# A change to a kernel

A Trainium2 kernel in Tile. Each change is traced through the code before it is run; then its result is given, and at the end why.

## The inputs

From the reference program:

~~~python
D_MODEL = 1024
BATCH = 1
SEQ = 256
DEPTH = 2
BLOCK = 128
EPS = 1e-6
NEG = -1e30
MLA_HEADS = 8
MLA_Q_RANK = 256
MLA_KV_RANK = 128
MLA_NOPE = 64
MLA_ROPE = 32
MLA_V = 64
MLA_WIDTH = MLA_HEADS * MLA_V
ROPE_THETA = 10000.0
SWA_HEADS = 8
SWA_KV_HEADS = 2
SWA_GROUP = SWA_HEADS // SWA_KV_HEADS
SWA_HEAD_DIM = 64
SWA_WINDOW = 128
SWA_WIDTH = SWA_HEADS * SWA_HEAD_DIM
SWA_KV_WIDTH = SWA_KV_HEADS * SWA_HEAD_DIM
DIFF_HEADS = 4
DIFF_HEAD_DIM = 64
DIFF_WIDTH = DIFF_HEADS * 2 * DIFF_HEAD_DIM
REL_BUCKETS = 32
REL_MAX_DIST = 128
REL_HEADS = SWA_HEADS + DIFF_HEADS
N_BRANCH = 3
IN_SPLITS = (MLA_Q_RANK, MLA_KV_RANK, MLA_ROPE, MLA_WIDTH,
             SWA_WIDTH, SWA_KV_WIDTH, SWA_KV_WIDTH, SWA_WIDTH,
             DIFF_WIDTH, DIFF_WIDTH, DIFF_WIDTH, DIFF_WIDTH,
             N_BRANCH * D_MODEL)
IN_COLS = sum(IN_SPLITS)
N_EVEN = (DEPTH + 1) // 2
N_ODD = DEPTH // 2
LRU_WIDTH = D_MODEL // 2
LRU_BLOCKS = 8
LRU_BLOCK = LRU_WIDTH // LRU_BLOCKS
TOP_K = 2
def setup_inputs(seed=0):
    out = dict(first_inputs(seed))
    for name, value in second_inputs(seed + 1).items():
        if name != "x":
            out[name + "_2"] = value
    return out
def setup_inputs(seed=0):
    import zlib
    import numpy as np
    out = dict(_drawn_inputs(seed))
    spreads = {}
    factors = {'g_q': 4.65,
     'sink': 8.0,
     'norm_mix_2': 2.936,
     'norm_ffn_2': 2.77,
     'norm_final_2': 8.11,
     'ev_ga_b_2': 8.0,
     'ev_gx_b_2': 8.0,
     'ev_f_b_2': 15.131,
     'od_gate_b_2': 5.156,
     'od_head_norm_2': 4.667}
    for name, (base, spread) in spreads.items():
        noise = np.random.default_rng([zlib.crc32(name.encode()), seed]).standard_normal(out[name].shape)
        drawn = base * np.exp(spread * noise) if base else spread * noise
        out[name] = __import__('jax').numpy.asarray(drawn.astype(out[name].dtype))
    for name, factor in factors.items():
        out[name] = (out[name] * factor).astype(out[name].dtype)
    return out
~~~

## The kernel

This version passes the check below. Parts that the changes do not touch are left out, as marked.

~~~python
import math
from contextlib import ExitStack
import concourse.bass as bass
import concourse.tile as tile
from concourse import mybir
F32 = mybir.dt.float32
F32R = mybir.dt.float32r
U32 = mybir.dt.uint32
I32 = mybir.dt.int32
AF = mybir.ActivationFunctionType
OP = mybir.AluOpType
AX = mybir.AxisListType
PSUM = bass.MemoryType.PSUM
DRAM = bass.MemoryType.DRAM
EPS = 1e-6
NEG = -1e30
D = 1024
T = 2
# ... lines 19 to 23 left out
def _span(a, b):
    return list(range(a, b))
# ... lines 26 to 32 left out
def _ukv_cols(part):
    c = []
    for h in range(8):
        c += _span(h * 128 + part * 64, h * 128 + part * 64 + 64)
    return c
def layouts():
    L = {}
    def wide(key, idx, rows, c0, c1, n=512):
        return [((key, i), idx, rows, _span(c0 + i * n, min(c0 + i * n + n, c1)))
                for i in range(-(-(c1 - c0) // n))]
    def cut(key, idx, rows, cols, n):
        return [((key, i), idx, rows, cols[i * n:i * n + n]) for i in range(len(cols) // n)]
# ... lines 45 to 52 stand in the diff
        + cut((l, "qb"), (l,), R, _swa_q_cols(), 128)
        + cut((l, "kb"), (l,), R, _span(1440, 1568), 128)
        + cut((l, "vb"), (l,), R, _span(1568, 1696), 128)
        + wide((l, "zb"), (l,), R, 1696, 2208)
        + cut((l, "qc"), (l,), R, _span(2208, 2720), 128)
        + cut((l, "kc"), (l,), R, _span(2720, 3232), 128)
        + wide((l, "vc"), (l,), R, 3232, 3744)
        + wide((l, "zc"), (l,), R, 3744, 4256)
        + wide((l, "g"), (l,), R, 4256, 7328)))
    L["w_uq"] = two(lambda l: wide((l, "uq"), (l,), _span(0, 256), 0, 768, 384))
# ... lines 63 to 65 left out
        L[w] = two(lambda l: wide((l, "wo", b), (l,), _span(0, 512), 0, 1024))
# ... lines 67 to 89 left out
        at = 0
# ... lines 91 to 101 left out
CST = [("ident", 128), ("upper", 128), ("ones", 128), ("lower_s", 128), ("upper_s", 128),
       ("zeros", 128), ("causal", 128), ("iota", 128), ("chunk", 128), ("cos", 128), ("sin", 128), ("rev8", 16)]
def table(fields):
    at, out = 0, {}
# ... lines 106 to 136 left out
    cst = np.concatenate([c[n].astype(f) for n, _ in CST], 1)
# ... lines 138 to 143 left out
    hot = np.zeros((32, 512), f)
    hot[bucket, np.arange(511)] = 1
    far = np.zeros((12, 512), f)
# ... lines 147 to 202 left out
OFF = offsets()
# ... lines 204 to 206 left out
class Gen:
    def __init__(self, tc, A, ctx):
        self.tc, self.nc, self.A, self.ctx = tc, tc.nc, A, ctx
        nc = self.nc
        self.cp = ctx.enter_context(tc.tile_pool(name="keep", bufs=1))
        self.pp = ctx.enter_context(tc.tile_pool(name="ps", bufs=2, space=PSUM))
        cp = self.cp
        self.x = [cp.tile([128, D], F32, name="x%d" % t) for t in range(T)]
        self.cst = cp.tile([128, table(CST)[1]], F32, name="cst")
        self.cols = cp.tile([128, table(COLS)[1]], F32, name="cols")
# ... lines 217 to 228 stand in the diff
        self.xp = ctx.enter_context(tc.tile_pool(name="fm", bufs=1))
        self.sp = ctx.enter_context(tc.tile_pool(name="small", bufs=2))
# ... lines 231 to 236 stand in the diff
    def col(self, n, i=0, w=1):
        a = BF_COLS[n][0] + i
        return self.cols[:, a:a + w]
# ... lines 240 to 250 stand in the diff
        return self.pp.tile([128, 512], F32, name="sb", tag="sb", bufs=2)
    def mb(self):
        return self.pp.tile([128, 512], F32, name="mb", tag="mb", bufs=2)
    def fetch(self, src, n):
        i = self.fetched % sum(r[2] for r in self.rings)
        self.fetched += 1
        for pool, name, bufs in self.rings:
            if i < bufs:
                break
            i -= bufs
        r = pool.tile([128, self.unit], F32, name=name, tag=name, bufs=bufs)
        self.nc.sync.dma_start(r[:, :n], src)
        return r
    def split(self, raw, n):
        nc = self.nc
        h = self.wp.tile([128, self.unit], F32R, name="wh", tag="wh", bufs=self.nparts)
        lo = self.wp.tile([128, self.unit], F32R, name="wl", tag="wl", bufs=self.nparts)
# ... lines 268 to 270 left out
    def flat(self, w, at, per, n):
        a = self.A[w]
        return bass.AP(tensor=a.tensor, offset=a.offset + at, ap=[[per, 128], [1, n]])
    def part(self, w, key, k0, kk):
        at, nk, n = OFF[w, key]
        h, lo = self.split(self.fetch(self.flat(w, at + k0 * n, nk * n, kk * n), kk * n), kk * n)
# ... lines 277 to 280 left out
        mm(ps, ah, bh, start=start, stop=False)
        mm(ps, ah, bl, start=False, stop=False)
        mm(ps, al, bh, start=False, stop=stop)
    def ts(self, w, key, fm, ks=None, outs=None, first=True, last=True, t_outer=False):
        at, nk, n = OFF[w, key]
# ... lines 286 to 305 left out
    def ws(self, w, key, out, xh, xl, nk=8, cols=None, part=None):
        h, lo = part or self.part(w, key, 0, nk)
# ... lines 308 to 320 left out
    def rstd(self, sp, ss, scale, eps):
        v = sp.tile([128, ss.shape[1]], F32, name="var")
        self.nc.vector.tensor_scalar(v, ss, scale, eps, op0=OP.mult, op1=OP.add)
        return self.power(sp, v, [128, ss.shape[1]])
    def to_fm(self, src, nb, dh, dl, scale=None, b0=0):
        nc = self.nc
        for b in range(0, nb, 4):
            m = min(4, nb - b)
            ps = self.mb().rearrange("p (b c) -> p b c", c=128)
            for i in range(m):
                nc.tensor.transpose(ps[:, i, :], src[:, (b + i) * 128:(b + i + 1) * 128], self.ident)
            h, lo = dh[:, b0 + b:b0 + b + m, :], dl[:, b0 + b:b0 + b + m, :]
            if scale is None:
                nc.scalar.activation(h, ps[:, :m, :], AF.Copy)
                nc.vector.tensor_sub(lo, ps[:, :m, :], h.bitcast(F32))
            else:
                for i, j, s in scale(b, m):
                    nc.scalar.activation(h[:, i:j, :], ps[:, i:j, :], AF.Copy, scale=s)
                    nc.vector.scalar_tensor_tensor(lo[:, i:j, :], ps[:, i:j, :], s,
                                                   h[:, i:j, :].bitcast(F32),
                                                   op0=OP.mult, op1=OP.subtract)
    def new_fm(self):
# ... lines 343 to 370 stand in the diff
        self.ca = cp.tile([128, 8], F32, name="ca")
        c = self.col("c", 0, 8)
# ... lines 373 to 389 stand in the diff
        nc.scalar.dma_start(
            bass.AP(tensor=d.tensor, offset=d.offset,
                    ap=[[128 * (SKEW + 1), 12], [SKEW + 1, 128], [1, 512]]),
            tb[:, None, :].to_broadcast([12, 128, 512]))
    def bias(self, pool, h, t):
        b = pool.tile([128, 2, 256], F32, name="bias", bufs=3)
        d = self.skew
        self.nc.sync.dma_start(b, bass.AP(
# ... lines 398 to 432 stand in the diff
        nc.scalar.activation(s, ps, AF.Tanh, scale=0.5)
        nc.vector.scalar_tensor_tensor(s, s, 1.0, ps, op0=OP.add, op1=OP.mult)
        return s
    def exp_rows(self, p, src, nm, sums):
        for i in range(len(sums)):
            self.nc.scalar.activation(p[:, i, :], src[:, i, :], AF.Exp, bias=nm[:, i:i + 1],
                                      accum_out=sums[i])
    def p_fm(self, p, nh, nk=2):
        nc = self.nc
        ps = self.mb()[:, :nh * nk * 128].rearrange("p (h k q) -> p h k q", k=nk, q=128)
# ... lines 443 to 461 left out
    def mla_in(self, l):
        nc, ap = self.nc, self.ap
# ... lines 464 to 470 stand in the diff
            tok = slice(t * 128, t * 128 + 128)
            ss = self.sp.tile([128, 2], F32, name="ss")
            j = self.sp.tile([128, 512], F32, name="junk", bufs=1)
            nc.scalar.activation(j[:, :256], ps[:, :256], AF.Square, accum_out=ss[:, 0:1])
            nc.scalar.activation(j[:, 256:384], ps[:, 256:384], AF.Square, accum_out=ss[:, 1:2])
            v = self.sp.tile([128, 2], F32, name="var")
            nc.vector.tensor_scalar(v[:, 0:1], ss[:, 0:1], 1.0 / 256, EPS, op0=OP.mult, op1=OP.add)
            nc.vector.tensor_scalar(v[:, 1:2], ss[:, 1:2], 1.0 / 128, EPS, op0=OP.mult, op1=OP.add)
# ... lines 479 to 483 left out
            pt = self.mb().rearrange("p (b c) -> p b c", c=128)
# ... lines 485 to 495 left out
    def rope(self, dst, src, t, scaled, n):
        nc, ap = self.nc, self.ap
        ca, sa = self.c("cos"), self.c("sin")
# ... lines 499 to 501 left out
        def tab(x, i, j):
# ... lines 503 to 507 left out
    def mla_up(self, l):
        nc, mp, ap = self.nc, self.mp, self.ap
# ... lines 510 to 521 left out
        for t in range(T):
            qt = mp.tile([128, 8, 128], F32, name="qT", bufs=2)
            for g in range(2):
                pt = self.mb().rearrange("p (b c) -> p b c", c=128)
# ... lines 526 to 531 left out
        for b in range(2):
            ps = self.mm().rearrange("p (b c) -> p b c", c=256)
            for i in range(2):
                c = (2 * b + i) * 128
                self.ws(None, None, ps[:, i, :], kh, kl, 1, slice(c, c + 128), part)
            kt = self.kT[b].rearrange("p (b two) c -> p b two c", two=2)
            nc.scalar.activation(kt[0:64, :, 0, :], ps[0:64], AF.Copy)
# ... lines 539 to 543 left out
        for t in range(T):
            v = mp.tile([128, 512], F32, name="v", bufs=3)
# ... lines 546 to 553 stand in the diff
        oh, ol = self.branch_out()
        for t in range(T):
            sums = mp.tile([128, 8], F32, name="sums")
            op = self.mb()
            for hp in range(4):
                sp = self.sb().rearrange("p (i k) -> p i k", k=256)
                for i in range(2):
                    h = 2 * hp + i
                    nc.tensor.matmul(sp[:, i, :], self.qT[t][:96, h, :],
# ... lines 563 to 569 stand in the diff
                    h = 2 * hp + i
                    for k in range(2):
# ... lines 572 to 575 left out
            s = slice(t * 128, t * 128 + 128)
            self.to_fm(ob, 4, oh[:, :, s], ol[:, :, s])
        return oh, ol
    def silz(self, l, which):
        return [self.silu2(ps) for ps in self.ts("w_in", ((l, which), 0), self.fmx)]
    def heads_fm(self, w, key, nb, name, scale, bufs):
        out = self.mp.tile([128, nb, 256], F32, name=name, bufs=bufs)
        for b in range(0, nb, 2):
            m = min(2, nb - b)
            ps = self.mm().rearrange("p (b c) -> p b c", c=256)
            for i in range(m):
                self.ws(w, (key, b + i), ps[:, i, :], self.xh, self.xl)
            self.nc.scalar.activation(out[:, b:b + m, :], ps[:, :m, :], AF.Copy, scale=scale)
        return out
# ... lines 590 to 596 stand in the diff
            v = mp.tile([128, 512], F32, name="v", bufs=3)
            nc.scalar.activation(v[:, :128], outs[t], AF.Copy)
            self.v.append(v)
    def add_max(self, dst, ps, bias, first, m):
        self.nc.vector.tensor_tensor_reduce(dst, ps, bias, 1.0, first, OP.add, OP.max, m)
    def swa(self, l, sil):
        nc, mp = self.nc, self.mp
        sink = self.br("sink%d" % l)
        oh, ol = self.branch_out()
        for t in range(T):
# ... lines 607 to 609 left out
            op = self.mb()
            for j in range(2):
                for g in range(2):
# ... lines 613 to 619 stand in the diff
                                         self.qT[gs, 2 * j + i, t * 128:t * 128 + 128],
                                         self.kT[gs, 0, :], start=True, stop=True)
# ... lines 622 to 640 left out
            s = slice(t * 128, t * 128 + 128)
            self.to_fm(ob, 4, oh[:, :, s], ol[:, :, s])
        return oh, ol
# ... lines 644 to 650 stand in the diff
            v = mp.tile([128, 512], F32, name="v", bufs=3)
            nc.scalar.activation(v, outs[t], AF.Copy)
            self.v.append(v)
    def diff(self, l, sil):
        nc, mp = self.nc, self.mp
# ... lines 656 to 668 left out
        oh, ol = self.branch_out()
        for t in range(T):
            sums = mp.tile([128, 2, 4], F32, name="sumd")
            op = self.mb()
            for j in range(2):
                bias = self.bias(self.bp, 8 + 2 * j, t)
                ps, pc = [], []
                for c in range(2):
                    sp = self.sb().rearrange("p (i k) -> p i k", k=256)
                    cs = slice(c * 64, c * 64 + 64)
                    for i in range(2):
                        nc.tensor.matmul(sp[:, i, :], self.qT[cs, 2 * j + i, t * 128:t * 128 + 128],
# ... lines 681 to 687 stand in the diff
                    n = mp.tile([128, 2], F32, name="nm2", bufs=4)
                    nc.vector.tensor_scalar(n, m, -1.0, None, op0=OP.mult)
                    self.exp_rows(p, p, n, [sums[:, c, 2 * j + i:2 * j + i + 1] for i in range(2)])
                    pc.append(p)
                s0, s1 = (sums[:, c, 2 * j:2 * j + 2] for c in range(2))
                cf = mp.tile([128, 2], F32, name="cf")
                nc.vector.reciprocal(cf, s1)
# ... lines 695 to 705 left out
            ss = mp.tile([128, 4], F32, name="dss")
            for h in range(4):
                jt = self.sp.tile([128, 512], F32, name="junk", bufs=1)
                nc.scalar.activation(jt[:, :128], op[:, h * 128:h * 128 + 128], AF.Square,
                                     accum_out=ss[:, h:h + 1])
# ... lines 711 to 724 left out
        nc, fp = self.nc, self.fp
# ... lines 726 to 731 left out
    def join(self, l, b, o, gt):
        nc, fp = self.nc, self.fp
        oh, ol = o
        def fm(k, t):
            s = slice(t * 128, t * 128 + 128)
            return oh[:, k, s], ol[:, k, s]
        if b == 0:
            self.y = [fp.tile([128, D], F32, name="y", bufs=2) for _ in range(T)]
        for n in range(2):
            s = slice(n * 512, n * 512 + 512)
            outs = self.ts(("w_o_mla", "w_o_swa", "w_o_diff")[b], ((l, "wo", b), n), fm)
            for t in range(T):
                if b == 0:
# ... lines 745 to 779 stand in the diff
            en = ctx.enter_context
            dp = en(tc.tile_pool(name="dram", bufs=1, space=DRAM))
            self.np_ = en(tc.tile_pool(name="mod", bufs=1))
# ... lines 783 to 798 stand in the diff
                with tc.tile_pool(name="bias%d" % l, bufs=2) as self.bp:
                    self.swa_in(l)
                    gt = self.gates(l, 0)
# ... lines 802 to 819 stand in the diff
        nc = self.nc
        z, q, s = (pool.tile([128, w], F32, name=name + i) for i in "zqs")
        nc.vector.tensor_scalar(z, e, 2.0, None, op0=OP.add)
# ... lines 823 to 825 left out
        nc.vector.tensor_scalar(s, q, 2.0 / 17, 2.0 / 15, op0=OP.mult, op1=OP.add)
        for n in (13, 11, 9, 7, 5, 3, 1):
            nc.vector.tensor_mul(s, s, q)
            nc.vector.tensor_scalar(s, s, 2.0 / n, None, op0=OP.add)
# ... lines 830 to 846 left out
    def even(self):
        tc, nc, A = self.tc, self.nc, self.A
        with ExitStack() as ctx:
            en = ctx.enter_context
            self.mp = mp = en(tc.tile_pool(name="eat", bufs=2))
# ... lines 852 to 854 left out
            for n in ("ev_ga_w_2", "ev_gx_w_2"):
                w = fp.tile([128, 4, 128], F32, name=n)
                nc.gpsimd.memset(w, 0.0)
                for p in range(2):
                    nc.scalar.dma_start(w[p * 64:p * 64 + 64, :, p * 64:p * 64 + 64], bass.AP(
                        tensor=A[n].tensor, offset=A[n].offset + p * 4096,
                        ap=[[64, 64], [8192, 4], [1, 64]]))
                bd.append(w)
# ... lines 863 to 866 left out
            ls = self.soft_minus(fp, self.col("lam", 0, 4), 4, "sl")
# ... lines 868 to 874 stand in the diff
                ps = self.mm().rearrange("p (b c) -> p b c", c=256)
                for i in range(2):
                    self.ws("ev_w_in_2", ("xr", b + i), ps[:, i, :], self.xh, self.xl)
                nc.scalar.activation(xr[:, b:b + 2, 3:259], ps, AF.Copy)
            xc = fp.tile([128, 4, 256], F32, name="xc")
            for b in range(4):
                nc.vector.tensor_scalar(xc[:, b, :], xr[:, b, 0:256], self.col("conv_w", b),
                                        self.col("conv_b", b), op0=OP.mult, op1=OP.add)
# ... lines 883 to 893 left out
            th = []
# ... lines 895 to 953 left out
    def fox(self, lf, mh, ml):
        nc, mp = self.nc, self.mp
        a = BF_CST["ones"][0]
        ones_lower = self.cst[:, a:a + 256]
        a = BF_CST["zeros"][0]
        mask = self.cst[:, a:a + 256]
        for t in range(T):
            nk = t + 1
            w = nk * 128
            tok = slice(t * 128, t * 128 + 128)
            sums = mp.tile([128, 8], F32, name="sums")
            op = self.mb()
# ... lines 966 to 972 stand in the diff
                    hs = [2 * (b + i) + par for i in range(2)]
                    for i, h in enumerate(hs):
# ... lines 975 to 977 left out
                        nc.tensor.matmul(sp[:, i, :w], self.qT[ds, b + i, tok],
                                         self.kT[ds, b + i, :w], start=True, stop=False)
# ... lines 980 to 991 left out
                    for i, h in enumerate(hs):
                        for k in range(nk):
                            nc.tensor.matmul(op[:, h * 64:h * 64 + 64], pT[:, i, k, :],
                                             self.v[k][:, h * 64:h * 64 + 64],
                                             start=k == 0, stop=k == nk - 1)
            ob = self.finish(op, sums, None, 8)
            self.to_fm(ob, 4, mh[:, :, tok], ml[:, :, tok], b0=4)
    def ffn(self):
        tc, nc = self.tc, self.nc
        with ExitStack() as ctx:
            en = ctx.enter_context
            fp = en(tc.tile_pool(name="fmx", bufs=2))
# ... lines 1004 to 1010 stand in the diff
            for b in range(nb):
                ps = self.mm().rearrange("p (b c) -> p b c", c=256)
                self.ws("ev_ffn_w1_2", ("f1", b), ps[:, 0, :], self.xh, self.xl)
                self.ws("ev_ffn_w3_2", ("f3", b), ps[:, 1, :], self.xh, self.xl)
                u = fp.tile([128, 256], F32, name="fu")
                nc.scalar.activation(u, ps[:, 0, :], AF.Tanh, scale=0.5)
                nc.vector.scalar_tensor_tensor(u, u, 1.0, ps[:, 0, :], op0=OP.add, op1=OP.mult)
                nc.vector.tensor_mul(u, u, ps[:, 1, :])
                nc.scalar.activation(ah[:, b, :], u, AF.Copy, scale=0.5)
# ... lines 1020 to 1034 left out
    def odd(self):
        tc, nc, A = self.tc, self.nc, self.A
        with ExitStack() as ctx:
            en = ctx.enter_context
            self.mp = mp = en(tc.tile_pool(name="oat", bufs=2))
            fp = en(tc.tile_pool(name="omx", bufs=1))
            g = self.gain("norm_mix1")
            gw = fp.tile([16, 512], F32, name="gw")
            nc.scalar.dma_start(gw, A["od_gate_w2_2"])
# ... lines 1044 to 1047 left out
            nc.vector.tensor_copy(chunk, self.c("chunk"))
            hn = fp.tile([128, 8], F32, name="hn")
# ... lines 1050 to 1056 stand in the diff
                l = fp.tile([128, 16], F32, name="l", bufs=2)
                nc.vector.tensor_copy(l, ol[t])
                pt = self.mb()
                nc.tensor.transpose(pt[:16, :128], l, self.ident)
                nc.scalar.activation(lt[:, t * 128:t * 128 + 128], pt[:16, :128], AF.Copy)
# ... lines 1062 to 1076 left out
            def flat(x):
                return x.rearrange("p a b -> p (a b)")
# ... lines 1079 to 1154 left out
            for t in range(T):
                tok = slice(t * 128, t * 128 + 128)
                for b in range(0, 4, 2):
# ... lines 1158 to 1168 left out
                    ss = mp.tile([128, 2], F32, name="gss")
                    for i in range(2):
                        j = self.sp.tile([128, 512], F32, name="junk", bufs=1)
                        nc.scalar.activation(j[:, :256], ps[:, i, :], AF.Square,
                                             accum_out=ss[:, i:i + 1])
# ... lines 1174 to 1183 left out
            def fm(k, t):
                s = slice(t * 128, t * 128 + 128)
                return mh[:, k, s], ml[:, k, s]
            self.residual("od_w_out_2", "odo", fm)
    def route(self, fp):
        tc, nc, A = self.tc, self.nc, self.A
        g = self.gain("norm_ffn1")
        rt = fp.tile([128, 8, 8], F32, name="rt")
        nc.scalar.dma_start(rt, A["od_router_2"])
        h2, l2 = (x.rearrange("p (t a) b -> p t (a b)", t=2) for x in self.new_fm())
# ... lines 1194 to 1210 stand in the diff
            nc.vector.tensor_copy(lg[:, t, :], ps[:, :8])
        rev = self.c("rev8").rearrange("p (t e) -> p t e", e=8)
        B = [128, 2, 8]
        def tiny(n, w=8):
            return fp.tile([128, 2, w], F32, name=n)
        def top(l, n):
            m, eq, j, oh = tiny(n + "m", 1), tiny(n + "q"), tiny(n + "j", 1), tiny(n + "o")
            nc.vector.tensor_reduce(m, l, axis=AX.X, op=OP.max)
            nc.vector.tensor_tensor(eq, l, m.to_broadcast(B), op=OP.is_equal)
# ... lines 1220 to 1233 left out
        G, M, tmp = tiny("rG"), tiny("rM"), tiny("rT")
# ... lines 1235 to 1239 left out
        ps = self.mb()
        nc.tensor.matmul(ps[:, 0:8], self.c("upper_s"), M[:, 0, :], start=True, stop=True)
        nc.vector.tensor_copy(pos[:, 0, :], ps[:, 0:8])
        ps = self.mb()
        nc.tensor.matmul(ps[:, 0:8], self.c("ones"), M[:, 0, :], start=True, stop=False)
        nc.tensor.matmul(ps[:, 0:8], self.c("upper_s"), M[:, 1, :], start=False, stop=True)
        nc.vector.tensor_copy(pos[:, 1, :], ps[:, 0:8])
        ps = self.mb()
        nc.tensor.matmul(ps[:, 0:8], self.c("ones"), M[:, 0, :], start=True, stop=False)
        nc.tensor.matmul(ps[:, 0:8], self.c("ones"), M[:, 1, :], start=False, stop=True)
# ... lines 1250 to 1253 left out
        half = tiny("rG5")
        nc.vector.tensor_scalar(half, G, 0.5, None, op0=OP.mult)
# ... lines 1256 to 1263 left out
        pt = self.mb()
# ... lines 1265 to 1270 left out
        for src, dst in ((self.th, eh), (self.tl, el)):
# ... lines 1272 to 1311 left out
        src = self.ev[w][e, c, :, k * 512:k * 512 + m]
        r = self.fetch(src if len(src.shape) == 2 else src.rearrange("e p m -> (e p) m"), m)
        h, lo = self.split(r, m)
# ... lines 1315 to 1318 left out
        yh = pool.tile([128, D], F32R, name="yh", bufs=1)
        yl = pool.tile([128, D], F32R, name="yl", bufs=1)
# ... lines 1321 to 1332 left out
    def crowded(self, fp, dp, G, M, pos):
# ... lines 1334 to 1336 left out
        with tc.If(most > 128):
# ... lines 1338 to 1344 left out
            with tc.For_i(0, NE, 1) as i:
# ... lines 1346 to 1348 left out
                two = [[c[:, 2 * j + t:2 * j + t + 1] for t in range(T)] for j in range(3)]
# ... lines 1350 to 1354 left out
    def moe(self, out, final=True):
        tc, nc = self.tc, self.nc
        with ExitStack() as ctx:
            en = ctx.enter_context
            dp = en(tc.tile_pool(name="dram2", bufs=1, space=DRAM))
# ... lines 1360 to 1364 left out
            G, M, pos = self.route(fp)
# ... lines 1366 to 1370 left out
            for i, (e, c) in enumerate(steps):
# ... lines 1372 to 1381 left out
                if c == 6:
                    self.spread(yo, ga[e][2], cols(G, e), fp)
            self.crowded(fp, dp, G, M, pos)
# ... lines 1385 to 1392 stand in the diff
def program(tc, A, out, ctx, parts=("L0", "L1", "even", "ffn", "odd", "moe", "final")):
    g = Gen(tc, A, ctx)
# ... lines 1395 to 1400 stand in the diff
    if "ffn" in parts:
# ... lines 1402 to 1408 left out
def kernel(**inputs):
# ... lines 1410 to 1414 left out
    for n, a in pack(inputs, np).items():
        arrays["in_%s_dram" % n] = a
        args[n] = nc.dram_tensor("in_%s_dram" % n, a.shape, mybir.dt.from_np(a.dtype),
                                 kind="ExternalInput").ap()
# ... lines 1419 to 1423 left out
~~~

## The check

Each version is built for the chip and then run in the instruction-level simulator with its race detector on. The run must end, and the outputs must be finite and agree with the reference within bounds. A version can fail by a data race, a semaphore race, a deadlock, NaN or inf, wrong values, a read of memory that it has not written, or a refusal by the build. The simulator fills memory that was never written with NaN and refuses most reads of bytes that still belong to an earlier tile. Tile gives a tile its slot at its first write; tiles of one tag take their slots in the order in which the code first writes them, while other ready work may be reordered; a deadlock over slots is found when the kernel is built.

## Change 1, to the kernel above

~~~diff
--- before.py
+++ after.py
@@ -45,8 +45,10 @@
     def two(f):
         return [g for l in range(2) for g in f(l)]
     R = _span(0, 1024)
-    L["w_ada"] = two(lambda l: [((l, "ada", i), (l,), R, _span(i * 1024, i * 1024 + 1024))
-                                for i in range(3)])
+    L["w_ada"] = two(lambda l: (
+        [((l, "in", i), (l,), R, _span(1024 + i * 256, 1280 + i * 256) + _span(i * 256, i * 256 + 256))
+         for i in range(4)]
+        + [((l, "gate", i), (l,), R, _span(2048 + i * 512, 2560 + i * 512)) for i in range(2)]))
     L["w_in"] = two(lambda l: (
         [(((l, "A"), 0), (l,), R, _span(0, 416))]
         + wide((l, "za"), (l,), R, 416, 928)
@@ -217,12 +219,6 @@
         self.bro = cp.tile([128, table(BRO)[1]], F32, name="bro")
         self.mhalf = cp.tile([128, 8], F32, name="mhalf")
         nc.sync.dma_start(self.cols, A["cols"])
-        for t in range(T):
-            nc.sync.dma_start(self.x[t], A["x"][t * 128:t * 128 + 128, :])
-        nc.scalar.dma_start(self.cst, A["cst"])
-        m = A["bro"].shape[1]
-        nc.scalar.dma_start(self.bro, bass.AP(tensor=A["bro"].tensor, offset=A["bro"].offset,
-                                              ap=[[0, 128], [1, m]]))
         nc.gpsimd.memset(self.mhalf, -0.5)
         self.ident = self.c("ident")
         self.wp = ctx.enter_context(tc.tile_pool(name="w", bufs=4))
@@ -231,6 +227,16 @@
         self.unit, self.nparts = 1024, 5
         self.rings = [(self.wp, "raw", 4)]
         self.fetched = 0
+    def begin(self):
+        nc, A = self.nc, self.A
+        nc.sync.dma_start(self.cst, A["cst"])
+        for t in range(T):
+            nc.sync.dma_start(self.x[t], A["x"][t * 128:t * 128 + 128, :])
+    def begin_rest(self):
+        m = self.A["bro"].shape[1]
+        a = self.A["bro"]
+        self.nc.sync.dma_start(self.bro, bass.AP(tensor=a.tensor, offset=a.offset,
+                                                 ap=[[0, 128], [1, m]]))
     def c(self, n):
         a, w = BF_CST[n]
         return self.cst[:, a:a + w]
@@ -240,11 +246,11 @@
     def br(self, n):
         a, w = BF_BRO[n]
         return self.bro[:, a:a + w]
-    def row(self, dst, n):
+    def row(self, dst, n, c=0):
         i = ROWS.index(n)
         a = self.A["rows"]
-        self.nc.sync.dma_start(dst, bass.AP(tensor=a.tensor, offset=a.offset + i * D,
-                                            ap=[[0, 128], [1, D]]))
+        self.nc.sync.dma_start(dst, bass.AP(tensor=a.tensor, offset=a.offset + i * D + c,
+                                            ap=[[0, 128], [1, dst.shape[1]]]))
     def mm(self):
         return self.pp.tile([128, 512], F32, name="mm", tag="mm", bufs=4)
     def sb(self):
@@ -343,28 +349,34 @@
         self.xh = self.xp.tile([128, 8, 256], F32R, name="xh")
         self.xl = self.xp.tile([128, 8, 256], F32R, name="xl")
         return self.xh, self.xl
-    def sumsq(self, sp, src, n=1):
-        w = src.shape[1] // 2
-        ss = sp.tile([128, 2], F32, name="ss")
-        for i in range(2):
+    def squares(self, srcs):
+        nc, sp = self.nc, self.sp
+        ss = sp.tile([128, 2], F32, name="xss", bufs=4)
+        for i, src in enumerate(srcs):
             j = sp.tile([128, 512], F32, name="junk", bufs=1)
-            self.nc.scalar.activation(j[:, :w], src[:, i * w:i * w + w], AF.Square,
-                                      accum_out=ss[:, i:i + 1])
-        s = sp.tile([128, 1], F32, name="ss1")
-        self.nc.vector.tensor_add(s, ss[:, 0:1], ss[:, 1:2])
+            nc.scalar.activation(j, src, AF.Square, accum_out=ss[:, i:i + 1])
+        s = sp.tile([128, 1], F32, name="xss1", bufs=4)
+        nc.vector.tensor_add(s, ss[:, 0:1], ss[:, 1:2])
         return s
-    def norm(self, sp, t, g, b=None):
+    def halves(self, x):
+        return [x[:, 0:512], x[:, 512:1024]]
+    def x_rstd(self, t):
+        return self.rstd(self.sp, self.squares(self.halves(self.x[t])), 1.0 / D, EPS)
+    def scaled(self, t, r, s, g, b=None):
         nc = self.nc
-        r = self.rstd(sp, self.sumsq(sp, self.x[t]), 1.0 / D, EPS)
-        xn = self.xp.tile([128, D], F32, name="xn")
-        nc.vector.scalar_tensor_tensor(xn, self.x[t], r, g, op0=OP.mult, op1=OP.mult)
+        n = s.stop - s.start
+        xn = self.xp.tile([128, 512], F32, name="xn", bufs=2)[:, :n]
+        nc.vector.scalar_tensor_tensor(xn, self.x[t][:, s], r, g, op0=OP.mult, op1=OP.mult)
         if b is not None:
             nc.vector.tensor_add(xn, xn, b)
-        s = slice(t * 128, t * 128 + 128)
-        return xn, s
-    def norm_fm(self, sp, t, g, b=None):
-        xn, s = self.norm(sp, t, g, b)
-        self.to_fm(xn, 8, self.xh[:, :, s], self.xl[:, :, s])
+        return xn
+    def norm_fm(self, t, g, b=None):
+        r = self.x_rstd(t)
+        tok = slice(t * 128, t * 128 + 128)
+        w = D // len(g)
+        for i in range(len(g)):
+            xn = self.scaled(t, r, slice(i * w, i * w + w), g[i], b and b[i])
+            self.to_fm(xn, w // 128, self.xh[:, :, tok], self.xl[:, :, tok], b0=i * w // 128)
     def prepare(self):
         nc, cp, A = self.nc, self.cp, self.A
         th = cp.tile([128, 8], F32, name="cth")
@@ -373,17 +385,17 @@
         nc.scalar.activation(th, c, AF.Tanh, scale=0.5)
         nc.vector.scalar_tensor_tensor(th, th, 1.0, c, op0=OP.add, op1=OP.mult)
         nc.vector.tensor_scalar(self.ca, th, 0.5, None, op0=OP.mult)
-    def bias_table(self, pool, dp):
+    def bias_table(self, dp):
         nc, A = self.nc, self.A
-        hot = pool.tile([32, 512], F32, name="hot")
-        far = pool.tile([12, 512], F32, name="far")
-        rb = pool.tile([32, 12], F32, name="rb")
+        hot = self.mp.tile([32, 512], F32, name="hot", tag="p", bufs=4)
+        far = self.mp.tile([12, 512], F32, name="far", tag="p", bufs=4)
+        rb = self.sp.tile([32, 12], F32, name="rb", bufs=1)
         nc.scalar.dma_start(hot, A["hot"])
         nc.scalar.dma_start(far, A["far"])
         nc.scalar.dma_start(rb, A["rel_bias"])
         ps = self.mb()
         nc.tensor.matmul(ps[:12, :], rb, hot, start=True, stop=True)
-        tb = pool.tile([12, 512], F32, name="tb")
+        tb = far
         nc.vector.tensor_add(tb, ps[:12, :], far)
         self.skew = dp.tile([12, 128 * (SKEW + 1)], F32, name="skew")
         d = self.skew
@@ -398,35 +410,48 @@
             tensor=d.tensor, offset=d.offset + h * 128 * (SKEW + 1) + 127 + 128 * (1 - t),
             ap=[[SKEW, 128], [128 * (SKEW + 1), 2], [1, 256]]))
         return b
-    def ada(self, l, i, consume):
+    def ada(self, l, kind, i, b0):
         nc, A = self.nc, self.A
-        acc = self.np_.tile([128, D], F32, name="acc", bufs=1)
+        acc = self.np_.tile([128, 512], F32, name="acc", bufs=2)
         nc.gpsimd.memset(acc, 0.0)
         b = A["b_ada"]
-        nc.sync.dma_start(acc[0:1, :], b[l:l + 1, i * D:i * D + D])
-        at, nk, n = OFF["w_ada", (l, "ada", i)]
-        for k in range(nk):
-            raw = self.fetch(self.flat("w_ada", at + k * n, nk * n, n), n)
-            nc.vector.scalar_tensor_tensor(acc, raw[:, :n], self.ca[:, k:k + 1], acc,
-                                           op0=OP.mult, op1=OP.add)
-        for half in range(2):
-            ps = self.mb()
-            s = slice(half * 512, half * 512 + 512)
-            nc.tensor.matmul(ps, self.c("ones"), acc[:, s], start=True, stop=True)
-            consume(s, ps)
-    def ada_in(self, l):
+        w = 512 // len(b0)
+        for j, c in enumerate(b0):
+            nc.sync.dma_start(acc[0:1, j * w:j * w + w], b[l:l + 1, c:c + w])
+        at, nk, n = OFF["w_ada", (l, kind, i)]
+        for k in range(0, nk, 2):
+            raw = self.fetch(self.flat("w_ada", at + k * n, nk * n, 2 * n), 2 * n)
+            for j in range(2):
+                nc.vector.scalar_tensor_tensor(acc, raw[:, j * n:j * n + n],
+                                               self.ca[:, k + j:k + j + 1], acc,
+                                               op0=OP.mult, op1=OP.add)
+        h = self.np_.tile([128, 512], F32R, name="acch")
+        lo = self.np_.tile([128, 512], F32R, name="accl")
+        nc.scalar.activation(h, acc, AF.Copy)
+        nc.vector.tensor_sub(lo, acc, h.bitcast(F32))
+        ps = self.mb()
+        nc.tensor.matmul(ps, self.ones, h, start=True, stop=False)
+        nc.tensor.matmul(ps, self.ones, lo, start=False, stop=True)
+        return ps
+    def ada_in(self, l, q):
         nc = self.nc
-        self.gA = self.xp.tile([128, D], F32, name="gA")
-        self.gB = self.np_.tile([128, D], F32, name="gB")
-        self.row(self.gA, "g_pre%d" % l)
-        A, B = self.gA, self.gB
-        self.ada(l, 1, lambda s, ps: nc.vector.scalar_tensor_tensor(
-            A[:, s], ps, 1.0, A[:, s], op0=OP.add, op1=OP.mult))
-        self.ada(l, 0, lambda s, ps: nc.scalar.activation(B[:, s], ps, AF.Copy))
+        if q == 0:
+            self.ab = []
+        g = self.np_.tile([128, 256], F32, name="gpre", bufs=2)
+        self.row(g, "g_pre%d" % l, q * 256)
+        ps = self.ada(l, "in", q, (1024 + q * 256, q * 256))
+        ab = self.np_.tile([128, 512], F32, name="AB", bufs=4)
+        nc.vector.scalar_tensor_tensor(ab[:, 0:256], ps[:, 0:256], 1.0,
+                                       g, op0=OP.add, op1=OP.mult)
+        nc.scalar.activation(ab[:, 256:512], ps[:, 256:512], AF.Copy)
+        self.ab.append(ab)
     def ada_gate(self, l):
         self.gG = G = self.np_.tile([128, D], F32, name="gG")
         self.row(G, "g_post%d" % l)
-        self.ada(l, 2, lambda s, ps: self.nc.vector.tensor_mul(G[:, s], ps, G[:, s]))
+        for i in range(2):
+            s = slice(i * 512, i * 512 + 512)
+            ps = self.ada(l, "gate", i, (2048 + i * 512,))
+            self.nc.vector.tensor_mul(G[:, s], ps, G[:, s])
     def silu2(self, ps):
         nc, mp = self.nc, self.mp
         s = mp.tile([128, 512], F32, name="sil", bufs=3)
@@ -464,7 +489,7 @@
         outs = self.ts("w_in", ((l, "A"), 0), self.fmx, t_outer=True)
         self.cqh = ap.tile([128, 3, 256], F32R, name="cqh")
         self.cql = ap.tile([128, 3, 256], F32R, name="cql")
-        self.kT = [self.mp.tile([128, 4, 256], F32, name="kT", bufs=3) for _ in range(2)]
+        self.kT = [self.mp.tile([128, 4, 256], F32, name="kT", bufs=2) for _ in range(2)]
         sc = [self.col("g_q%d" % l, 0), self.col("g_q%d" % l, 1), self.col("g_kv%d" % l)]
         for t in range(T):
             ps = outs[t]
@@ -546,8 +571,8 @@
             nc.scalar.activation(v, outs[t], AF.Copy)
             self.v.append(v)
     def branch_out(self):
-        oh = self.fp.tile([128, 4, 256], F32R, name="oh", tag="fm4", bufs=4)
-        ol = self.fp.tile([128, 4, 256], F32R, name="ol", tag="fm4", bufs=4)
+        oh = self.fp.tile([128, 4, 256], F32R, name="oh", tag="fm4", bufs=2)
+        ol = self.fp.tile([128, 4, 256], F32R, name="ol", tag="fm4", bufs=2)
         return oh, ol
     def mla(self, l, sil):
         nc, mp = self.nc, self.mp
@@ -563,7 +588,7 @@
                                      self.kT[h // 4][:96, h % 4, :], start=True, stop=True)
                 nm = mp.tile([128, 2], F32, name="nm", bufs=4)
                 nc.vector.tensor_reduce(nm, sp, axis=AX.X, op=OP.max, negate=True)
-                p = mp.tile([128, 2, 256], F32, name="p", bufs=4)
+                p = mp.tile([128, 2, 256], F32, name="p", tag="p", bufs=4)
                 self.exp_rows(p, sp, nm, [sums[:, 2 * hp + i:2 * hp + i + 1] for i in range(2)])
                 pT = self.p_fm(p, 2)
                 for i in range(2):
@@ -590,7 +615,7 @@
     def swa_in(self, l):
         nc, mp = self.nc, self.mp
         self.qT = self.heads_fm("w_in", (l, "qb"), 4, "qT", 0.125, 2)
-        self.kT = self.heads_fm("w_in", (l, "kb"), 1, "kT", 1.0, 3)
+        self.kT = self.heads_fm("w_in", (l, "kb"), 1, "kS", 1.0, 1)
         outs = self.ts("w_in", ((l, "vb"), 0), self.fmx)
         self.v = []
         for t in range(T):
@@ -613,7 +638,7 @@
                     h0 = g * 4 + 2 * j
                     bias = self.bias(self.bp, h0, t)
                     sp = self.sb().rearrange("p (i k) -> p i k", k=256)
-                    p = mp.tile([128, 2, 256], F32, name="p", bufs=4)
+                    p = mp.tile([128, 2, 256], F32, name="p", tag="p", bufs=4)
                     gs = slice(g * 64, g * 64 + 64)
                     for i in range(2):
                         nc.tensor.matmul(sp[:, i, :],
@@ -644,7 +669,7 @@
     def diff_in(self, l):
         nc, mp = self.nc, self.mp
         self.qT = self.heads_fm("w_in", (l, "qc"), 4, "qT", 0.125, 2)
-        self.kT = self.heads_fm("w_in", (l, "kc"), 4, "kT", 1.0, 3)
+        self.kT = self.heads_fm("w_in", (l, "kc"), 4, "kT", 1.0, 2)
         outs = self.ts("w_in", ((l, "vc"), 0), self.fmx)
         self.v = []
         for t in range(T):
@@ -681,7 +706,7 @@
                                          self.kT[cs, 2 * j + i, :], start=True, stop=True)
                     ps.append(sp)
                 for c in range(2):
-                    p = mp.tile([128, 2, 256], F32, name="p", bufs=4)
+                    p = mp.tile([128, 2, 256], F32, name="p", tag="p", bufs=4)
                     m = mp.tile([128, 2], F32, name="nm", bufs=4)
                     for i in range(2):
                         self.add_max(p[:, i, :], ps[c][:, i, :], bias[:, i, :], -3e38, m[:, i:i + 1])
@@ -745,35 +770,31 @@
                     nc.vector.scalar_tensor_tensor(self.y[t][:, s], gt[t][:, s], 1.0, outs[t],
                                                    op0=OP.add, op1=OP.mult)
                 else:
-                    tmp = fp.tile([128, 512], F32, name="tmp", bufs=1)
+                    tmp = fp.tile([128, 512], F32, name="tmp", bufs=2)
                     nc.vector.scalar_tensor_tensor(tmp, gt[t][:, s], 1.0, outs[t],
                                                    op0=OP.add, op1=OP.mult)
                     nc.vector.tensor_add(self.y[t][:, s], self.y[t][:, s], tmp)
     def merge(self, l):
         nc, fp = self.nc, self.fp
-        yf = []
-        for t in range(T):
-            h = fp.tile([128, 8, 128], F32R, name="yh", tag="fm4", bufs=4)
-            lo = fp.tile([128, 8, 128], F32R, name="yl", tag="fm4", bufs=4)
-            self.to_fm(self.y[t], 8, h, lo)
-            yf.append((h, lo))
+        yh, yl = self.new_fm()
+        for t in range(T):
+            s = slice(t * 128, t * 128 + 128)
+            self.to_fm(self.y[t], 8, yh[:, :, s], yl[:, :, s])
         def fm(k, t):
-            return yf[t][0][:, k, :], yf[t][1][:, k, :]
+            s = slice(t * 128, t * 128 + 128)
+            return yh[:, k, s], yl[:, k, s]
         o = [self.ts("w_out", ((l, "out"), n), fm, t_outer=n == 1) for n in range(2)]
         for t in range(T):
-            ss = self.sp.tile([128, 2], F32, name="ss")
+            ss = self.squares([o[n][t] for n in range(2)])
+            tmp = []
             for n in range(2):
-                j = self.sp.tile([128, 512], F32, name="junk", bufs=1)
-                nc.scalar.activation(j, o[n][t], AF.Square, accum_out=ss[:, n:n + 1])
-            s1 = self.sp.tile([128, 1], F32, name="ss1")
-            nc.vector.tensor_add(s1, ss[:, 0:1], ss[:, 1:2])
-            r = self.rstd(self.sp, s1, 1.0 / D, 16 * EPS)
+                z = fp.tile([128, 512], F32, name="tmp", bufs=2)
+                nc.vector.tensor_mul(z, o[n][t], self.gG[:, n * 512:n * 512 + 512])
+                tmp.append(z)
+            r = self.rstd(self.sp, ss, 1.0 / D, 16 * EPS)
             for n in range(2):
-                s = slice(n * 512, n * 512 + 512)
-                tmp = fp.tile([128, 512], F32, name="tmp", bufs=1)
-                nc.vector.scalar_tensor_tensor(tmp, o[n][t], r, self.gG[:, s],
-                                               op0=OP.mult, op1=OP.mult)
-                nc.vector.tensor_add(self.x[t][:, s], self.x[t][:, s], tmp)
+                x = self.x[t][:, n * 512:n * 512 + 512]
+                nc.vector.scalar_tensor_tensor(x, tmp[n], r, x, op0=OP.mult, op1=OP.add)
     def first(self, layers=(0, 1)):
         tc = self.tc
         with ExitStack() as ctx:
@@ -783,16 +804,28 @@
             self.mp = en(tc.tile_pool(name="att", bufs=2))
             self.fp = en(tc.tile_pool(name="mix", bufs=2))
             self.prepare()
-            self.ada_in(layers[0])
-            with tc.tile_pool(name="tab", bufs=1) as tp:
-                self.bias_table(tp, dp)
+            l0 = layers[0]
+            self.ones = self.np_.tile([128, 128], F32R, name="ones")
+            one = self.xp.tile([128, 512], F32, name="xn", bufs=2)[:, :128]
+            tc.nc.gpsimd.memset(one, 1.0)
+            tc.nc.scalar.activation(self.ones, one, AF.Copy)
+            for q in range(4):
+                self.ada_in(l0, q)
+                if q == 0:
+                    self.begin()
             for l in layers:
                 self.new_fm()
-                for t in range(T):
-                    self.norm_fm(self.sp, t, self.gA, self.gB)
+                A, B = ([ab[:, i:i + 256] for ab in self.ab] for i in (0, 256))
+                if l == l0:
+                    self.norm_first(A, B)
+                else:
+                    for t in range(T):
+                        self.norm_fm(t, A, B)
                 with tc.tile_pool(name="mla%d" % l, bufs=1) as self.ap:
                     self.mla_in(l)
-                    self.ada_gate(l)
+                    if l == l0:
+                        self.begin_rest()
+                        self.bias_table(dp)
                     self.mla_up(l)
                     sil = self.silz(l, "za")
                     o_a = self.mla(l, sil)
@@ -802,18 +835,33 @@
                     sil = self.silz(l, "zb")
                     self.join(l, 0, o_a, gt)
                     o_b = self.swa(l, sil)
+                    self.ada_gate(l)
                     self.diff_in(l)
                     gt = self.gates(l, 1)
                     sil = self.silz(l, "zc")
                     self.join(l, 1, o_b, gt)
                     if l + 1 in layers:
-                        self.ada_in(l + 1)
+                        for q in range(4):
+                            self.ada_in(l + 1, q)
                     o_c = self.diff(l, sil)
                 gt = self.gates(l, 2)
                 self.join(l, 2, o_c, gt)
                 self.merge(l)
+    def norm_first(self, A, B):
+        nc = self.nc
+        r = [self.x_rstd(t) for t in range(T)]
+        for q in range(4):
+            ps = self.mb().rearrange("p (b c) -> p b c", c=256)
+            for t in range(T):
+                xn = self.scaled(t, r[t], slice(q * 256, q * 256 + 256), A[q], B[q])
+                for i in range(2):
+                    nc.tensor.transpose(ps[:, i, t * 128:t * 128 + 128], xn[:, i * 128:i * 128 + 128],
+                                        self.ident)
+            h, lo = self.xh[:, 2 * q:2 * q + 2, :], self.xl[:, 2 * q:2 * q + 2, :]
+            nc.scalar.activation(h, ps, AF.Copy)
+            nc.vector.tensor_sub(lo, ps, h.bitcast(F32))
     def gain(self, n):
-        g = self.xp.tile([128, D], F32, name="gA")
+        g = self.gp.tile([128, D], F32, name="gA")
         self.row(g, n)
         return g
     def log1p(self, pool, e, w, name):
@@ -868,7 +916,7 @@
             nc.vector.tensor_scalar(sp2, ls, -2.0, None, op0=OP.mult)
             self.new_fm()
             for t in range(T):
-                self.norm_fm(self.sp, t, g)
+                self.norm_fm(t, self.halves(g))
             xr = fp.tile([128, 4, 259], F32, name="xr")
             nc.gpsimd.memset(xr[:, :, 0:3], 0.0)
             for b in range(0, 4, 2):
@@ -966,7 +1014,7 @@
             for b in range(0, 4, 2):
                 for par in range(2):
                     sp = self.sb().rearrange("p (i k) -> p i k", k=256)
-                    p = mp.tile([128, 2, 256], F32, name="p", bufs=4)
+                    p = mp.tile([128, 2, 256], F32, name="p", tag="p", bufs=4)
                     m = mp.tile([128, 2], F32, name="nm", bufs=4)
                     n = mp.tile([128, 2], F32, name="nm2", bufs=4)
                     ds = slice(par * 64, par * 64 + 64)
@@ -1004,7 +1052,7 @@
             g = self.gain("norm_ffn0")
             self.new_fm()
             for t in range(T):
-                self.norm_fm(self.sp, t, g)
+                self.norm_fm(t, self.halves(g))
             nb = FF // 128
             ah = fp.tile([128, nb, 256], F32R, name="ah", bufs=1)
             al = fp.tile([128, nb, 256], F32R, name="al", bufs=1)
@@ -1050,7 +1098,7 @@
             nc.vector.tensor_scalar(hn, self.col("head_norm", 0, 8), 0.5, None, op0=OP.mult)
             self.new_fm()
             for t in range(T):
-                self.norm_fm(self.sp, t, g)
+                self.norm_fm(t, self.halves(g))
             ol = self.ts("od_w_in_2", ("lr", 0), self.fmx)
             lt = fp.tile([16, 256], F32, name="lt")
             for t in range(T):
@@ -1194,17 +1242,17 @@
         self.th, self.tl = [h2[:, t, :] for t in range(T)], [l2[:, t, :] for t in range(T)]
         lg = fp.tile([128, 2, 8], F32, name="lg")
         for t in range(T):
-            xn, _ = self.norm(self.sp, t, g)
-            h, lo = self.th[t], self.tl[t]
-            nc.scalar.activation(h, xn, AF.Copy)
-            nc.vector.tensor_sub(lo, xn, h.bitcast(F32))
-            f = fp.tile([128, 8, 128], F32, name="tf")
-            for b in range(0, 8, 4):
+            r = self.x_rstd(t)
+            f = fp.tile([128, 8, 128], F32, name="tf", bufs=2)
+            for i in range(2):
+                s = slice(i * 512, i * 512 + 512)
+                xn = self.scaled(t, r, s, g[:, s])
+                nc.scalar.activation(self.th[t][:, s], xn, AF.Copy)
+                nc.vector.tensor_sub(self.tl[t][:, s], xn, self.th[t][:, s].bitcast(F32))
                 pt = self.mb().rearrange("p (b c) -> p b c", c=128)
-                for i in range(4):
-                    nc.tensor.transpose(pt[:, i, :], xn[:, (b + i) * 128:(b + i) * 128 + 128],
-                                        self.ident)
-                nc.scalar.activation(f[:, b:b + 4, :], pt, AF.Copy)
+                for j in range(4):
+                    nc.tensor.transpose(pt[:, j, :], xn[:, j * 128:j * 128 + 128], self.ident)
+                nc.scalar.activation(f[:, 4 * i:4 * i + 4, :], pt, AF.Copy)
             ps = self.mb()
             for k in range(8):
                 nc.tensor.matmul(ps[:, :8], f[:, k, :], rt[:, k, :], start=k == 0, stop=k == 7)
@@ -1385,8 +1433,9 @@
             if final:
                 gf = self.gain("norm_final")
                 for t in range(T):
-                    r = self.rstd(self.sp, self.sumsq(self.sp, self.x[t]), 1.0 / D, EPS)
-                    nc.vector.scalar_tensor_tensor(self.x[t], self.x[t], r, gf, op0=OP.mult, op1=OP.mult)
+                    r = self.x_rstd(t)
+                    for x, g in zip(self.halves(self.x[t]), self.halves(gf)):
+                        nc.vector.scalar_tensor_tensor(x, x, r, g, op0=OP.mult, op1=OP.mult)
     def store(self, out):
         for t in range(T):
             self.nc.sync.dma_start(out[t * 128:t * 128 + 128, :], self.x[t])
@@ -1395,6 +1444,10 @@
     ls = [l for l in range(2) if "L%d" % l in parts]
     if ls:
         g.first(ls)
+    else:
+        g.begin()
+        g.begin_rest()
+    g.gp = ctx.enter_context(tc.tile_pool(name="gain", bufs=1))
     if "even" in parts:
         g.even()
     ring = ctx.enter_context(tc.tile_pool(name="ring", bufs=1, side="right"))
~~~

### Trace

1. The hunks, in order.
- `w_ada` layout: four "in" blocks of 512 columns (256 scale, 256 shift) and two "gate" blocks per layer.
- `__init__`: the loads of `x`, `cst` and `bro` move to `begin` and `begin_rest`, all on `nc.sync`.
- `row` gains a column offset and takes its width from `dst`.
- `squares`, `x_rstd`, `scaled`, `norm_fm`: tags `xss`, `xss1`, and `xn` [128,512] with 2 slots.
- `bias_table`: `hot` and `far` join tag `p` (4 slots); `tb = far`.
- `ada`: `acc` [128,512], split into F32R `acch`/`accl`, two matmuls against `self.ones` into `mb`; `gpre` 2 slots, `AB` 4 slots.
- `kT` 3 to 2 slots, new tag `kS` with 1, `fm4` 4 to 2, `tmp` 1 to 2.
- `merge` writes `xh`/`xl` through `new_fm`; reads of PSUM `o` are reordered.
- `first`: new order, `norm_first`; `gain` moves to pool `gp`.
- `even`, `ffn`, `odd`, `route`, `moe`, `program`: callers adapted.

2. Moved loads. Does anything read `cst`, `x` or `bro` before its DMA is traced? `prepare` reads `self.col("c", 0, 8)`, loaded in `__init__`. `ada_in(l0, 0)` precedes `self.begin()`. It reads `rows`, `b_ada`, `w_ada`, `self.ca` and `self.ones`. The old `self.c("ones")` operand is gone, and `self.ones` comes from `memset(one, 1.0)` and an ACT copy just before the loop. `norm_first` is the first reader of `x` and `self.ident`, after `begin`. `bro` is loaded after `mla_in(l0)`, whose printed lines use `self.col("g_q..")`; the printed `br` reader is `sink` in `swa`, which comes later. Lines 479 to 483 and 485 to 495 are left out.

3. `ada` indices. For q=0, `b0 = (1024, 0)`, `w = 256`: row 0 of `acc` gets b[1024:1280] then b[0:256], matching `_span(1024, 1280) + _span(0, 256)`. For q=3: b[1792:2048], b[768:1024], matching i=3. With n=512, nk=8, fetches at k=0,2,4,6 take 1024 columns, equal to `self.unit`; k=6 covers 3072:4096 of a 4096 row and `ca` columns 6 and 7. `ab[:, 0:256]` is (scale+1)·g and `ab[:, 256:512]` the shift, as `gA` and `gB` were. Gate i=1: `w = 512`, b[2560:3072]. The indices agree.

4. New F32R operands. `h` is written by an ACT copy and `lo` by `tensor_sub`, both in SBUF; no DMA targets F32R, so the cast rule for DMA is not touched. The matmul has a 128-column stationary operand and 512 fp32 output columns, one bank. The group opens with `start=True` and closes with `stop=True`. DVE and ACT then read the same `ps` bank; it is one tile, and Tile serialises two engines on one bank within a tensor. `acch`/`accl` have one slot each, and their only readers are these matmuls, so the next call only waits.

5. `AB` slots. Layer 0 fills four slots; `norm_first` reads all four. Layer 1's `ada_in` is traced in layer 0's diff phase, after those readers, which depend on nothing later. Its four tiles live until `norm_fm(t, A, B)` of layer 1: four live, four slots.

6. `norm_first`. `r = [self.x_rstd(t) ...]` keeps two results of `power` alive from `self.sp`, a pool with `bufs=2`. The body of `power` is left out, so a narrower slot count there cannot be seen. For q=0, `ps` is [128,2,256]; t=0 transposes fill columns 0:128 of both blocks, t=1 fills 128:256. All 512 columns are written before the ACT copy into `xh[:, 0:2, :]`; q=3 writes blocks 6:8. Each `xn` is released by its two transposes. `one` takes an `xn` slot first and is freed by the copy to `ones`.

7. `norm_fm`. With four pieces `w = 256`, `to_fm(xn, 2, ..., b0=0,2,4,6)`; with halves `w = 512`, `b0 = 0, 4`. `b and b[i]` yields None or tests a list. All eight blocks are written per token tile.

8. `bias_table`. `hot` and `far` are 2048 bytes per partition, the size of `p` [128,2,256]. In `first`, `p` now carries `tag="p", bufs=4` in `mla`, `swa` and `diff`. `hot` is freed by the matmul, `far` by the skew DMA; both are traced before the first `p` of `mla`. The in-place add has one PSUM input and exactly overlapping SBUF source and destination.

9. `kT` with 2 slots. `mla_in` takes both; `mla` reads them. `swa_in` formerly needed the third and now uses `kS`. `diff_in` writes its `kT` after `mla` is traced, so the slot's readers precede it. Layer 1's `mla_in` needs both slots; diff's tile was released in `diff(0)`. `kS` of layer 1 waits on `swa(0)` only.

10. `fm4` with 2 slots. Each branch takes the pair `oh`, `ol`. The order is `mla`, `swa_in`, `gates`, `silz`, `join(0, o_a)`, `swa`. The first write of `o_b` is `to_fm` at the end of swa's t=0, traced after `join(0)`. Can a stalled `to_fm` hold what `join` needs? It holds `mb` tiles, while `join` goes through `ts`, whose body is left out; `ws` callers and the four live outputs in `merge` point to `mm`. The weight tags `raw`, `wh`, `wl` are taken in code order, and `join(0)` precedes swa's successors. The same holds for `join(1, o_b)` before `diff`. No cycle shows in the printed lines.

11. `ada_gate` after `swa`. `gG` has one slot; layer 1's write waits for `merge(0)`, traced earlier. Its `mb` tiles follow swa's `op`, which is released at the end of `swa`. `gG` is written before `merge` reads it.

12. `merge`. `new_fm` reuses the single `xh`/`xl` slots after `gates(l, 2)`, their last reader, which is traced earlier. `to_fm` fills eight blocks per token half. Four PSUM outputs fit `mm` with `bufs=4`. For each t, two `tmp` tiles live together in two slots; t=1 waits for t=0's updates of `x`, which need only `r`. The value x + (o·gG)·r equals the old x + (o·r)·gG up to rounding. The next layer's `new_fm` waits for the `w_out` matmuls.

13. Space. `mod` grows: `acc` 4, `acch`/`accl` 4, `gpre` 2, `AB` 8, `ones` 0.5 KiB against old `acc` 4 and `gB` 4, so +10.5 KiB. `tmp` adds 2 and `kS` 1. `gA` leaves `fm` (−4), `kT` −4, `fm4` −8; `xn` stays 4. Net −2.5 KiB from these during `first`. Later phases trade `gA` in `fm` for `gA` in `gain`, 4 KiB each, and `route` adds a second 4 KiB slot for `tf`.

14. Later phases. `g.gp` is opened after `first` closes its pools and before `even`. In `route`, `th[t]` is [128,1024], and halves 0:512 and 512:1024 are both written; `f` gets blocks 0:4 and 4:8 before the router matmul. `th`/`tl` writes come from `xn`, not from `xh`. The final norm multiplies matching halves of `x` and `gf`.

15. Weighing. No fault follows from the printed lines. The possible ones rank as a slot deadlock from the reduced `fm4`/`kT` counts or an unseen slot count in `power`, then an unseen early `bro` read. The riskiest new access is swa's `oh`/`ol` write with `bufs=2`, closed by `self.join(l, 0, o_a, gt)` standing before `o_b = self.swa(l, sil)`. The forecast is a pass.

Verdict before the run: it passes the check (chance of passing: 73 in 100).

### Result

The version passed the check.

## Why change 1 passed

A near version read memory that it had not written, or went out of bounds:

~~~text
RuntimeError: Attempt to read data for sbuf tensor ones_94 (id: 14) accessed memory that's uninitialized
~~~

From that version to this one:

~~~diff
--- before.py
+++ after.py
@@ -807,9 +807,11 @@
             l0 = layers[0]
             self.ones = self.np_.tile([128, 128], F32R, name="ones")
+            one = self.xp.tile([128, 512], F32, name="xn", bufs=2)[:, :128]
+            tc.nc.gpsimd.memset(one, 1.0)
+            tc.nc.scalar.activation(self.ones, one, AF.Copy)
             for q in range(4):
                 self.ada_in(l0, q)
                 if q == 0:
                     self.begin()
-                    self.tc.nc.scalar.activation(self.ones, self.c("ones"), AF.Copy)
             for l in layers:
                 self.new_fm()
~~~

The tightest spot is the new operand `self.ones`. After this change `ada` ends in two matmuls, the first of them `nc.tensor.matmul(ps, self.ones, h, start=True, stop=False)`, and the load of `self.cst` has moved into `begin()`, which `first` calls only after `self.ada_in(l0, 0)`. The first `ada` therefore needs a ones tile that does not come from `cst`.

The rule comes from the code order: dependencies are tracked from a tile's access history as the program is traced, so a read is tied to writes traced before it, and a write traced afterwards cannot feed it. Here `tc.nc.gpsimd.memset(one, 1.0)` and `tc.nc.scalar.activation(self.ones, one, AF.Copy)` stand above `for q in range(4):`, so all 128 columns of `ones` have a writer before the first matmul.

The near version lacked those lines. Its only write, `activation(self.ones, self.c("ones"), AF.Copy)`, stood under `if q == 0:` after `self.begin()`, that is, after both matmuls of trip q=0 were traced. The message names the tensor, `ones_94`, as uninitialized but not the reader; in the printed code the only reads of `self.ones` traced before that write are those two matmuls, and matmuls start in program order, so it is the first of them. On a chip (not run) that matmul would take leftover SBUF bytes as its stationary operand, spoiling scale and shift for columns 0:256 of layer 0.

The pass comes from the build and the simulator and settles nothing about the chip.

The trace in hindsight. The forecast was right. Step 2 decided it: `self.ones` "comes from `memset(one, 1.0)` and an ACT copy just before the loop". One clause of step 4 is false: the matmuls are not the only readers of `acch`, since `nc.vector.tensor_sub(lo, acc, h.bitcast(F32))` reads it too. That read is traced before the next call's write, so the step's conclusion holds.

Step 15 ranked the `oh`/`ol` write with `bufs=2` as riskiest, while the near version broke on `ones`. Steps 2 (`bro` readers), 6 (`power`) and 10 (`ts`) rested on left-out lines, and step 10 guessed that `ts` uses `mm`. The result settles those doubts: the build found no slot deadlock over `fm4`, `kT` or `power`, the pools fit, and the simulator saw no early read of `bro`.

To carry over. When constant loads are moved later to shorten the start of a kernel, list each operand of the instructions now traced first and find its writer above them in code order; a fill placed after the first loop trip leaves that trip reading an unwritten tile.
